# A change to a kernel

A Trainium2 kernel in raw Bass. Each change is traced through the code before it is run; then its result is given, and at the end why.

## The inputs

From the reference program:

~~~python
D_MODEL = 1024
BATCH = 1
SEQ = 512
DEPTH = 1
DEC_BATCH = 8
DEC_SEQ = 16
PAST_LEN = 256
CHUNK = 64
Q_BLOCK = 128
ROPE_THETA = 10000.0
EPS = 1e-6
RET_HEADS = 4
RET_DK = D_MODEL // RET_HEADS
RET_DV = 2 * RET_DK
RET_W_QK = RET_HEADS * RET_DK
RET_W_V = RET_HEADS * RET_DV
DIFF_HEADS = 8
DIFF_DH = D_MODEL // (2 * DIFF_HEADS)
DIFF_DV = 2 * DIFF_DH
DIFF_W_QK = DIFF_HEADS * 2 * DIFF_DH
DIFF_W_V = DIFF_HEADS * DIFF_DV
N_BRANCHES = 2
IN_COLS = 2 * RET_W_QK + 2 * RET_W_V + 2 * DIFF_W_QK + DIFF_W_V + N_BRANCHES * D_MODEL
N_GROUPS = 4
EXPERTS_PER_GROUP = 4
N_EXPERTS = N_GROUPS * EXPERTS_PER_GROUP
TOP_K = 2
D_EXPERT = 512
kernel_name = 'hybrid_retention_diffattn_hmoe_stream_step'
~~~

The reference program's inputs, by name, type and shape:

~~~text
x_prompt: float32 [1, 512, 1024]
x_sample: float32 [8, 16, 1024]
c_prompt: float32 [1, 1024]
c_sample: float32 [8, 1024]
cache_diff_k: float32 [1, 8, 256, 8, 128]
cache_diff_v: float32 [1, 8, 256, 8, 128]
state_ret: float32 [1, 8, 4, 256, 512]
w_ada: float32 [1, 1024, 6144]
b_ada: float32 [1, 6144]
norm1_g: float32 [1, 1024]
w_in: float32 [1, 1024, 11264]
diff_qnorm_g: float32 [1, 64]
diff_knorm_g: float32 [1, 64]
diff_lambda_q1: float32 [1, 64]
diff_lambda_k1: float32 [1, 64]
diff_lambda_q2: float32 [1, 64]
diff_lambda_k2: float32 [1, 64]
diff_subln_g: float32 [1, 128]
w_br_ret: float32 [1, 2048, 1024]
w_br_diff: float32 [1, 1024, 1024]
w_out: float32 [1, 1024, 1024]
norm2_g: float32 [1, 1024]
w_group: float32 [1, 1024, 4]
b_group: float32 [1, 4]
w_expert_router: float32 [1, 1024, 16]
b_expert: float32 [1, 16]
w1: float32 [1, 16, 1024, 512]
w3: float32 [1, 16, 1024, 512]
w2: float32 [1, 16, 512, 1024]
~~~

## The kernel

This version passes the check below. Parts that the changes do not touch are left out, as marked.

~~~python
import math
from contextlib import ExitStack
from typing import NamedTuple
import numpy as np
import concourse.bass as bass
from concourse import mybir
F32 = mybir.dt.float32
F32R = mybir.dt.float32r
I32 = mybir.dt.int32
BF16 = mybir.dt.bfloat16
ALU = mybir.AluOpType
ACT = mybir.ActivationFunctionType
AX = mybir.AxisListType.X
P = 128
# ... lines 15 to 27 left out
N_EXP = 16
# ... lines 29 to 33 left out
W = 512
# ... lines 35 to 37 left out
class Map:
    def __init__(self, nc, start, end):
        self.nc, self.at, self.end = nc, start, end
    def __call__(self, name, shape, dt, at=None):
        size = int(np.prod(shape[1:])) * 4
        off = self.at if at is None else at
        t = self.nc.alloc_sbuf_tensor_at(name, shape, dt, offset=off)
# ... lines 45 to 90 left out
class Order:
    def __init__(self, pieces, banks, jobs):
        self.piece, self.release, self.turn, self.done, self.job = {}, {}, {}, {}, {}
        for i, name in enumerate(pieces):
            for p in range(4):
                self.piece[name, p] = 4 * i + p
        before = [0] * NT
# ... lines 98 to 127 left out
        ad, sp = unit()
# ... lines 129 to 138 left out
def phase_r(nc, io, K):
# ... lines 140 to 146 left out
    with ExitStack() as ctx:
        sem = lambda name: K.semaphore("r_" + name)
        many = lambda name, n: [sem(f"{name}{i}") for i in range(n)]
        raw, lo, hi = K.ring
        S = nc.alloc_sbuf_tensor_at("r_S", [P, 8, RDV], F32, offset=K.wts_at + 32768)
        ada_raw = [nc.alloc_sbuf_tensor_at("a_raw0", [P, KT, W], F32, offset=K.wts_at + 32768)]
# ... lines 153 to 204 left out
        loaded, hi_done, lo_done, used = many("w_loaded", 4), sem("w_hi_done"), sem("w_lo_done"), sem("w_used")
# ... lines 206 to 216 left out
        weights = [name for name, p in o.piece if p == 0]
# ... lines 218 to 254 left out
        def _(sp):
# ... lines 256 to 260 left out
            def load_piece(name, p):
                n, h = o.piece[name, p], int(name[-1])
                if n >= 4:
                    sp.wait_ge(*uses[weights[n // 4 - 1], p])
                if name[:2] == "QK":
                    for c, col in enumerate((COL_RQ, COL_RK)):
                        src = w_in[p * 256:(p + 1) * 256, col + h * RDK:col + (h + 1) * RDK].rearrange("(k r) n -> r k n", k=2)
                        sp.dma_start(raw[:, p, :, c * RDK:(c + 1) * RDK], src).then_inc(loaded[p], 16)
                elif name[:2] == "BR":
                    sp.dma_start(raw[:, p], halves_of(io["w_br_ret"][0], h * RDV)[p]).then_inc(loaded[p], 16)
                else:
                    c0 = {"V": COL_RV + h * RDV, "G": COL_RG + h * RDV, "GR": COL_GATE + h * W, "DQ": COL_DQ, "DK": COL_DK}[name[:-1]]
                    sp.dma_start(raw[:, p], rows_of(w_in, c0)[p]).then_inc(loaded[p], 16)
# ... lines 274 to 410 left out
        def _(pool):
            def split_lo(name, p):
                pool.wait_ge(hi_done, o.piece[name, p] + 1)
                pool.tensor_tensor(lo[:, p], raw[:, p], hi[:, p].bitcast(F32), ALU.subtract).then_inc(lo_done, 1)
# ... lines 415 to 418 left out
            for name in weights:
                h = int(name[-1])
                for p in range(4 if name != "DK0" else 3):
                    split_lo(name, p)
                    if name[0] == "G" and name[1] != "R" and p == 0:
# ... lines 424 to 428 left out
                        for d in range(2):
                            diag = qz[:, d].rearrange("p b c -> p (b c)")
                            diag = bass.AP(tensor=diag.tensor, offset=diag.offset, ap=[list(diag.ap[0]), [2 * 32, 4], [32 + DEC_L, 2], [1, DEC_L]])
# ... lines 432 to 450 left out
        def _(act):
# ... lines 452 to 479 left out
            def split_hi(name, p):
                act.wait_ge(loaded[p], loads[name, p])
                act.activation(hi[:, p], raw[:, p], ACT.Copy).then_inc(hi_done, 1)
# ... lines 483 to 758 left out
        def _(pe):
# ... lines 760 to 808 left out
            def project(name, stat_hi, stat_lo, between):
                parts = [("", range(KT))] if name[:2] != "BR" else [("a", range(4)), ("b", range(4))]
                for part, ks in parts:
                    for k in ks:
# ... lines 813 to 815 left out
                        if kk == 0:
                            pe.wait_ge(lo_done, o.piece[name, p] + 1)
# ... lines 818 to 1016 left out
        self.out = ((248, 252, 256, 264, 272), (280, 282, 284, 286, 302))[i]
        self.bank = (((0, 1, 2, 0, 1), (2, 0, 1, 2, 0)), ((1,) * NT, (0, 1, 2, 0, 1)))[i]
        self.out_bank = ((1,) * NT, (0, 2, 0, 2, 1))[i]
    def unit(self, h, after):
        u = h - self.first - after
        return u // self.period if u >= 0 and u % self.period == 0 and u // self.period < UNITS else None
    def scored(self, h):
        return self.unit(h, 0)
    def combined(self, h):
        return self.unit(h, 2)
    def turned(self, h):
        return self.unit(h, 6)
    def valued(self, h):
        return self.unit(h, 8)
    def stream(self, h, after, every=4, count=DEC_B):
        b = h - self.cache - after
        return b // every if b >= 0 and b % every == 0 and b // every < count else None
    def keys_turned(self, h):
        return self.stream(h, 0)
    def s_scored(self, h):
        return self.stream(h, 3)
    def s_turned(self, h):
        return self.stream(h, 9)
    def s_valued(self, h):
        return self.stream(h, 17, 8, DEC_B // 2)
    def rows_squared(self, h, a):
        t = h - STEPS * RING_GROUPS.index(("K0", "V0", "K1", "V1")[2 * self.i + a]) - 2
        return t // 2 if 0 <= t < 2 * NT and t % 2 == 0 else None
    def rows_turned(self, h, a):
        return self.turns[a].index(h) if h in self.turns[a] else None
    def out_turned(self, h):
        return self.out.index(h) if h in self.out else None
def some(n):
    return n is not None
class Jobs:
    def __init__(self, halves):
        self.number, self.bank, self.turn = {}, {}, {}
        self.count = count = [0, 0, 0]
        def add(bank, *job):
            self.number[job], self.bank[job], self.turn[job] = len(self.number), bank, count[bank]
            count[bank] += 1
        for h in range(STEPS * len(DIFF_GROUPS)):
            for at in halves:
                i = at.i
                if some(at.scored(h)):
                    for m in (1, 0):
                        add(m, "S", i, at.scored(h), m)
                if some(at.valued(h)):
                    add(2, "P", i, at.valued(h))
                if some(at.s_valued(h)):
                    add(1, "V", i, at.s_valued(h))
                for a in range(2):
                    t = at.rows_turned(h, a)
                    if some(t):
                        add(at.bank[a][t], "T", i, a, t)
                if some(at.out_turned(h)):
                    add(at.out_bank[at.out_turned(h)], "O", i, at.out_turned(h))
                if some(at.turned(h)):
                    add(2, "A", i, at.turned(h))
                if some(at.s_turned(h)):
                    add(0, "B", i, at.s_turned(h))
                if some(at.keys_turned(h)):
                    add(0, "K", i, at.keys_turned(h), 0)
                    add(1, "K", i, at.keys_turned(h), 1)
                if some(at.s_scored(h)):
                    add(2, "C", i, at.s_scored(h))
RING, LEAD, EARLY, PIECES = 12, 4, 12, 12 * N_EXP
BIG = float(1 << 20)
def first_piece(kind, e):
    return {"W1": 12 * e - 4 if e else 0, "W3": 12 * e + (4 if e < N_EXP - 1 else 0), "W2": 12 * e + (12 if e < N_EXP - 2 else 16 if e < N_EXP - 1 else 8)}[kind]
class Experts:
    def __init__(self, nc, io, K, ctx, banks):
        self.io, self.K = io, K
        sem = lambda name: K.semaphore("m_" + name)
        many = lambda name, n: [sem(f"{name}{i}") for i in range(n)]
        base, hT, wt = K.phase_base, K.hT_at, K.wts_at
        piece = lambda name, at, dt=F32: nc.alloc_sbuf_tensor_at("m_" + name, [P, 2, W], dt, offset=at)
        row = lambda name, at: nc.alloc_sbuf_tensor_at("m_" + name, [P, D_MODEL], F32, offset=at)
        at = [base + 49152 + 4096 * p for p in range(3)] + [base + 88064]
        self.raw0 = [piece(f"raw_first{p}", at[p]) for p in range(4)]
        self.lo0 = [piece(f"lo_first{p}", at[p], F32R) for p in range(4)]
        self.hi0 = [piece(f"hi_first{p}", base + 4096 * p, F32R) for p in range(4)]
# ... lines 1099 to 1104 stand in the diff
        self.hi = [piece(f"hi{i}", hi_at[i], F32R) for i in range(RING)]
        sb = Map(nc, hT + 32768, hT + 40960)
        self.xe = [sb(f"m_xe{i}", [P, D_MODEL], F32) for i in range(2)]
        sb = Map(nc, wt + 32768, wt + 49152)
        self.xT = [[sb(f"m_xT{i}_{n}", [P, KT, P], F32R) for n in ("hi", "lo")] for i in range(2)]
        sb = Map(nc, wt + 32768, wt + 36864)
        last_aT = tuple(sb(f"m_aT_last_{n}", [P, 4, P], F32R) for n in ("hi", "lo"))
        sb = Map(nc, base + 32768, base + 40960)
        self.su = sb("m_su", [P, W], F32)
        self.aT_hi = sb("m_aT_hi", [P, 4, P], F32R)
        self.aT_lo = sb("m_aT_lo", [P, 4, P], F32R)
        self.aT = [(self.aT_hi, self.aT_lo)] * (N_EXP - 1)
        self.aT.append(last_aT)
        sb = Map(nc, base + 40960, base + 49152)
        self.yst = [sb(f"m_yst{i}", [P, D_MODEL], F32) for i in range(2)]
        sb = Map(nc, base + 61440, base + 71680)
        self.gt2 = sb("m_gt2", [P, 2, D_MODEL], F32)
        self.cf = sb("m_cf", [P, 5, 2, NT], F32)
        self.wv = sb("m_wv", [P, 2, NT], F32)
        self.ci = sb("m_ci", [P, 2, NT], I32)
        self.si = sb("m_si", [P, N_EXP], I32)
        self.prod = sb("m_prod", [P, 2, NT, N_EXP], F32)
        sb = Map(nc, K.after_small, K.sbuf_end)
        self.iota = sb("m_iota", [P, P], F32)
        self.posm = sb("m_posm", [P, NT, N_EXP], F32)
        self.tok_in = sb("m_tok_in", [P, NT, 2], F32)
        self.tok = nc.alloc_sbuf_tensor_at("m_tok", [P, NT, 2], BF16, offset=sb.at)
        assert sb.at + 32 <= K.sbuf_end
        self.oh = [nc.alloc_sbuf_tensor_at(f"m_oh{e}", [P, NT, P], BF16, offset=hi_at[6 + e // 3] + 1280 * (e % 3)) for e in range(N_EXP)]
        self.U, self.V, self.Y, self.T, self.AT, self.X = banks[0], banks[1], banks[2:4], banks[4:6], banks[6], banks[7]
        self.loaded0, self.hi0_done, self.lo0_done = many("first_loaded", 4), sem("first_hi_done"), sem("first_lo_done")
        self.loaded, self.hi_done, self.lo_done = many("loaded", RING), sem("hi_done"), sem("lo_done")
        self.used, self.rounds_done, self.posm_done = sem("pieces_used"), sem("rounds_done"), sem("places_done")
        self.oh_done, self.slots_done, self.slots_taken = map(sem, ("chosen", "slots_done", "slots_taken"))
        self.xe_zero, self.go, self.xe_in, self.consts, self.tok_done = sem("xe_zero"), sem("pool_goes_on"), many("xe_in", 2), sem("consts_in"), sem("tok_done")
        self.link = sem("dve_link")
        self.t_done, self.t_hi, self.t_lo, self.su_done, self.a_done, self.at_done, self.at_hi, self.at_lo = map(
            sem, ("x_turned", "x_hi", "x_lo", "su_done", "a_done", "a_turned", "a_hi", "a_lo"))
        self.y_taken, self.y_out, self.ci_done, self.gath = sem("y_taken"), many("y_out", 2), sem("rows_found"), many("gathered", NT)
        self.weighed, self.summed, self.gated, self.added_up = map(sem, ("weighed", "summed", "gated", "added_up"))
        self.gt2_in, self.out, self.stored, self.h2_out = sem("gt2_in"), sem("rows_out"), sem("round_stored"), sem("h2_out")
    def rounds(self, eng):
        eng.wait_ge(self.rounds_done, 1)
        return eng.value_load(self.K.rounds[0:1, 0:1], min_val=1, max_val=5)
    def source(self, n):
        if n < 4:
            w, e, p = "w1", 0, n
        else:
            e, i = (n - 4) // 12, (n - 4) % 12
            p = i % 4
            w = ("w3", "w1", "w2")[i // 4]
# ... lines 1156 to 1168 stand in the diff
    def piece_low(self, r, n):
        if n < 4:
            return self.lo0_done, n + 1
        return self.lo_done, r * (PIECES - 4) + n - 4 + 1
    def chosen(self, r, e):
        return self.oh_done, r * N_EXP + e + 1
    def rows_in(self, r, e):
        return self.xe_in[e % 2], r * (8 * N_EXP) + e // 2 * 16 + 16
    def y_stored(self, r, e):
        return self.y_out[e % 2], r * (8 * N_EXP) + e // 2 * 16 + 16
    def added(self, r, t):
        return self.added_up, r * NT + t + 1
    def list_taken(self, r, e):
        return self.slots_taken, r * 4 + (e if e < 2 else 2 if e < EARLY else 3) + 1
    def list_bank(self, e):
        return self.AT if e < 2 else self.X
    def steps(self):
        for m in range(PIECES):
            yield m, (m - 4) // 12, (m - 4) % 12
    def load_first(self, sp):
        for p in range(4):
            sp.dma_start(self.raw0[p][:], self.source(p)).then_inc(self.loaded0[p], 16)
    def run_sp(self, sp):
# ... lines 1192 to 1206 stand in the diff
                sp.wait_ge(*self.added(r, t))
                out = io["o_y_p"][0, t * P:(t + 1) * P] if t < NP_T else io["o_y_s"].rearrange("b l d -> (b l) d")
                sp.dma_start(out, self.K.x1[:, t]).then_inc(self.out, 16)
            sp.wait_ge(self.out, r * (NT * 16) + NT * 16)
            sp.sem_inc(self.stored, 1)
    def send_y(self, sp, r, e):
        sp.wait_ge(self.y_taken, r * (2 * N_EXP) + 2 * e + 2)
        sp.dma_start(self.io["yg"][e * P:(e + 1) * P], self.yst[e % 2][:]).then_inc(self.y_out[e % 2], 16)
    def run_pool(self, pool):
        R = self.rounds(pool)
        pool.wait_ge(self.xe_zero, 2)
        pool.wait_ge(self.h2_out, 16 * NT)
        with pool.Fori(0, R) as r:
            def fetch(e):
                pool.wait_ge(*self.list_taken(r, e))
                if e >= 2:
                    pool.wait_ge(self.t_done, r * (2 * N_EXP) + 2 * (e - 2) + 2)
                pool.sem_inc(self.go, 1)
                pool.indirect_dma_start(
                    out=self.xe[e % 2][:], out_offset=None, in_=self.io["xg"][0:NT * P, :],
                    in_offset=bass.IndirectOffsetOnAxis(ap=self.si[:, e:e + 1], axis=0),
                    bounds_check=NT * P - 1, oob_is_err=False).then_inc(self.xe_in[e % 2], 16)
            for e in range(N_EXP):
                fetch(e)
            pool.wait_ge(self.ci_done, r + 1)
            for e in range(N_EXP - 2, N_EXP):
                pool.wait_ge(*self.y_stored(r, e))
            pool.sem_inc(self.go, 1)
            for t in range(NT):
                for a in range(2):
                    pool.indirect_dma_start(
                        out=self.gx[a][t][:], out_offset=None, in_=self.io["yg"][:, :],
                        in_offset=bass.IndirectOffsetOnAxis(ap=self.ci[:, a, t:t + 1], axis=0),
                        bounds_check=N_EXP * CAP - 1, oob_is_err=False).then_inc(self.gath[t], 16)
    def run_act(self, act):
        R = self.rounds(act)
        with act.Fori(0, R) as r:
            def high_part(n):
                act.wait_ge(*self.piece_loaded(r, n))
                if n - RING >= 4:
                    act.wait_ge(*self.piece_used(r, n - RING))
                if n == 10:
                    act.wait_ge(self.slots_done, r * N_EXP + N_EXP)
                act.activation(self.hi[self.slot(n)][:], self.raw[self.slot(n)][:], ACT.Copy).then_inc(self.hi_done, 1)
            def take_x(e):
                for k in range(2):
                    act.wait_ge(self.t_done, r * (2 * N_EXP) + 2 * e + k + 1)
                    act.activation(self.xT[e % 2][0][:, 4 * k:4 * k + 4], self.T[k][:].rearrange("p (k c) -> p k c", c=P), ACT.Copy) \
                       .then_inc(self.t_hi, 1)
            def swish(e):
                act.wait_ge(*self.piece_used(r, first_piece("W1", e) + 3))
                if e:
                    act.wait_ge(self.at_done, r * N_EXP + e)
                act.activation(self.su[:], self.U[:], ACT.Silu).then_inc(self.su_done, 1)
            def take_y(e, j):
                act.wait_ge(*self.piece_used(r, first_piece("W2", e) + 2 * j + 1))
                if e >= 2:
                    act.wait_ge(*self.y_stored(r, e - 2))
                act.activation(self.yst[e % 2][:, j * W:(j + 1) * W], self.Y[j][:], ACT.Copy).then_inc(self.y_taken, 1)
            def take_a(e):
                act.wait_ge(self.at_done, r * N_EXP + e + 1)
                act.activation(self.aT[e][0][:], self.AT[:].rearrange("p (k c) -> p k c", c=P), ACT.Copy).then_inc(self.at_hi, 1)
            take_x(0)
            for m, e, i in self.steps():
                if m == 2:
                    take_x(1)
                if m == 4:
                    swish(0)
                if e >= 0:
                    if i == 0 and 0 < e < N_EXP - 1:
                        take_y(e - 1, 1)
                    if e < N_EXP - 1:
                        if i == 6:
                            take_a(e)
                        if i == 8:
                            swish(e + 1)
                            if e + 2 < N_EXP:
                                take_x(e + 2)
                        if i == 10 and e < N_EXP - 2:
                            take_y(e, 0)
# ... lines 1287 to 1294 left out
                if m + LEAD < PIECES:
# ... lines 1296 to 1301 left out
    def run_dve(self, dve, R, weigh):
        kind = lambda t: 0 if t < NP_T else 1
        with dve.Fori(0, R) as r:
# ... lines 1305 to 1309 left out
            def find_rows():
                ok, slot, inside, pos, eid = (self.cf[:, i] for i in range(5))
# ... lines 1312 to 1316 left out
                do(dve.scalar_tensor_tensor(slot, eid, float(CAP), pos, ALU.mult, ALU.add))
                do(dve.tensor_tensor(self.wv[:], self.K.wgt[:], ok, ALU.mult))
                dve.tensor_tensor(self.ci[:], slot, ok, ALU.mult).then_inc(self.ci_done, 1)
            def low_part(n):
                s = self.slot(n)
                dve.wait_ge(self.hi_done, r * (PIECES - 4) + n - 4 + 1)
                dve.tensor_tensor(self.lo[s][:], self.raw[s][:], self.hi[s][:].bitcast(F32), ALU.subtract).then_inc(self.lo_done, 1)
# ... lines 1324 to 1335 left out
            def multiply(e):
                dve.wait_ge(self.su_done, r * N_EXP + e + 1)
                dve.wait_ge(*self.piece_used(r, first_piece("W3", e) + 3))
# ... lines 1339 to 1355 left out
            for m, e, i in self.steps():
# ... lines 1357 to 1369 left out
                if m + LEAD < PIECES:
# ... lines 1371 to 1383 left out
    def run_pe(self, pe):
        K = self.K
        R = self.rounds(pe)
        with pe.Fori(0, R) as r:
# ... lines 1388 to 1414 left out
            def up(n, p, out, e):
                pe.wait_ge(*self.piece_low(r, n))
                hi, lo = (self.hi0[p], self.lo0[p]) if n < 4 else (self.hi[self.slot(n)], self.lo[self.slot(n)])
# ... lines 1418 to 1421 left out
            def down(e, p):
# ... lines 1423 to 1426 left out
                hi, lo = self.hi[self.slot(n)], self.lo[self.slot(n)]
# ... lines 1428 to 1470 left out
def phase_d(nc, io, K):
# ... lines 1472 to 1477 left out
    with ExitStack() as ctx:
        sem = lambda name: K.semaphore("d_" + name)
        many = lambda name, n: [sem(f"{name}{i}") for i in range(n)]
        raw, lo, hi = K.ring
# ... lines 1482 to 1489 left out
        at = sb.at
        qT0, kT0 = (sb(f"d_{n}T0", [P, HH, NT * P], F32) for n in "qk")
        sg = sb("d_sg", [P, NT, D_MODEL], F32, at=at)
        at = sb.at
        qT1, kT1 = (sb(f"d_{n}T1", [P, HH, NT * P], F32) for n in "qk")
        oT1 = [sb(f"d_oT1_{n}", [P, HH, NT * P], F32R, at=at + j * HH * NT * P * 4) for j, n in enumerate(("hi", "lo"))]
        at = sb.at
        v0 = sb("d_v0", [P, NT, W], F32)
        o1 = sb("d_o1", [P, NT, W], F32, at=at)
        at = sb.at
# ... lines 1500 to 1503 left out
        at = sb.at
# ... lines 1505 to 1519 left out
        at = K.phase_base + 8192
# ... lines 1521 to 1564 left out
        loaded, hi_done, lo_done, used = many("w_loaded", 4), sem("w_hi_done"), sem("w_lo_done"), sem("w_used")
# ... lines 1566 to 1605 left out
        def piece_used(eng, name, p):
            if p < 3:
                eng.wait_ge(used, 3 * group(name) + p + 1)
            else:
                bank_done(eng, name, NT - 1)
# ... lines 1611 to 1629 left out
        def _(sp):
            def load_piece(name, p):
                if group(name):
                    piece_used(sp, DIFF_GROUPS[group(name) - 1], p)
                sp.dma_start(raw[:, p], piece_source(name, p)).then_inc(loaded[p], 16)
# ... lines 1635 to 1733 left out
        def _(pool):
# ... lines 1735 to 1750 left out
            def low_part_out(p):
# ... lines 1752 to 1754 left out
                pool.tensor_tensor(lo[:, p], raw[:, p], hi[:, p].bitcast(F32), ALU.subtract).then_inc(lo_done, 1)
# ... lines 1756 to 1771 left out
        def _(act):
            def split_hi(name, p):
                act.wait_ge(loaded[p], 16 * (group(name) + (p == 3)))
                act.activation(hi[:, p], raw[:, p], ACT.Copy).then_inc(hi_done, 1)
# ... lines 1776 to 1951 left out
        def _(dve):
# ... lines 1953 to 2025 left out
                dve.tensor_scalar(o[i][:, t, h * P:(h + 1) * P], job_bank("P", i, u)[:, 0:P], sm[:, u % 4, 6:7], None, ALU.mult) \
# ... lines 2027 to 2070 left out
            def low_part(name, p):
                n = piece_number(name, p)
                dve.wait_ge(hi_done, n + 1)
                dve.tensor_tensor(lo[:, p], raw[:, p], hi[:, p].bitcast(F32), ALU.subtract).then_inc(lo_done, 1)
# ... lines 2075 to 2518 left out
def program(nc, io, stop=None):
    with ExitStack() as ctx:
# ... lines 2521 to 2529 left out
        K.ring = (nc.alloc_sbuf_tensor_at("ring_raw", [P, 4, 2, W], F32, offset=K.wts_at),
                  nc.alloc_sbuf_tensor_at("ring_lo", [P, 4, 2, W], F32R, offset=K.wts_at),
                  nc.alloc_sbuf_tensor_at("ring_hi", [P, 4, 2, W], F32R, offset=K.wts_at + 16384))
        sb.at = K.hT_at = K.wts_at + 49152
# ... lines 2534 to 2545 left out
INPUTS = ["x_prompt", "x_sample", "c_prompt", "c_sample", "cache_diff_k", "cache_diff_v", "state_ret", "w_ada", "b_ada",
          "norm1_g", "w_in", "diff_qnorm_g", "diff_knorm_g", "diff_lambda_q1", "diff_lambda_k1", "diff_lambda_q2",
          "diff_lambda_k2", "diff_subln_g", "w_br_ret", "w_br_diff", "w_out", "norm2_g", "w_group", "b_group",
          "w_expert_router", "b_expert", "w1", "w3", "w2"]
# ... lines 2550 to 2560 left out
    io = {name: nc.dram_tensor(name, a.shape, mybir.dt.from_np(a.dtype), kind="ExternalInput").ap() for name, a in arrays.items()}
# ... lines 2562 to 2566 left out
~~~

## The check

Each version is built for the chip and then run in the instruction-level simulator with its race detector on. The run must end, and the outputs must be finite and agree with the reference within bounds. A version can fail by a data race, a semaphore race, a deadlock, NaN or inf, wrong values, a read of memory that it has not written, or a refusal by the build. The simulator fills memory that was never written with NaN and refuses most reads of bytes that still belong to an earlier tile.

## Change 1, to the kernel above

~~~diff
--- before.py
+++ after.py
@@ -1099,6 +1099,7 @@
         at = [hT + 4096 * i for i in range(8)] + [wt + 4096 * i for i in range(4)]
         self.raw = [piece(f"raw{i}", at[i]) for i in range(RING)]
         self.lo = [piece(f"lo{i}", at[i], F32R) for i in range(RING)]
+        self.raw_pair = [nc.alloc_sbuf_tensor_at(f"m_raw_pair{i}", [P, 2, 2, W], F32, offset=at[2 * i]) for i in range(RING // 2)]
         self.gx = [[row(f"gx{a}_{t}", at[a * NT + t]) for t in range(NT)] for a in range(2)]
         hi_at = [wt + 16384 + 4096 * i for i in range(4)] + [base + 16384] + [base + 71680 + 4096 * i for i in range(4)] \
             + [base + 20480 + 4096 * i for i in range(3)]
@@ -1156,13 +1157,15 @@
             if n >= first_piece("W3", N_EXP - 1):
                 e, w = ((N_EXP - 1, "w3"), (N_EXP - 2, "w2"), (N_EXP - 1, "w2"))[(n - first_piece("W3", N_EXP - 1)) // 4]
             e += w == "w1"
-        if w == "w2":
-            return self.io[w][0, e, p % 2 * 256:p % 2 * 256 + 256, p // 2 * W:(p // 2 + 1) * W].rearrange("(k r) n -> r k n", k=2)
+        if n >= 4:
+            if w == "w2":
+                return self.io[w][0, e, :, p // 2 * W:(p // 2 + 1) * W].rearrange("(q k r) n -> r q k n", q=2, k=2)
+            return self.io[w][0, e, p * 256:(p + 2) * 256].rearrange("(q r k) n -> r q k n", q=2, k=2)
         return self.io[w][0, e, p * 256:(p + 1) * 256].rearrange("(r k) n -> r k n", k=2)
     def slot(self, n):
         return (n - 4) % RING
     def piece_loaded(self, r, n):
-        s, k = self.slot(n), (n - 4) // RING
+        s, k = self.slot(n) // 2 * 2, (n - 4) // RING
         return self.loaded[s], r * (16 * len(range(s + 4, PIECES, RING))) + 16 * k + 16
     def piece_used(self, r, n):
         return self.used, r * PIECES + n + 1
@@ -1192,15 +1195,15 @@
         io = self.io
         R = self.rounds(sp)
         with sp.Fori(0, R) as r:
-            for n in range(4, PIECES):
+            for n in range(4, PIECES, 2):
                 e = (n - 28) // 12
                 if n >= 28 and (n - 28) % 12 == 0:
                     self.send_y(sp, r, e)
                 if n == 8:
                     sp.wait_ge(*self.rows_in(r, 0))
                 if n - RING >= 4:
-                    sp.wait_ge(*self.piece_used(r, n - RING))
-                sp.dma_start(self.raw[self.slot(n)][:], self.source(n)).then_inc(self.loaded[self.slot(n)], 16)
+                    sp.wait_ge(*self.piece_used(r, n + 1 - RING))
+                sp.dma_start(self.raw_pair[self.slot(n) // 2][:], self.source(n)).then_inc(self.loaded[self.slot(n)], 16)
             for e in range(N_EXP - 2, N_EXP):
                 self.send_y(sp, r, e)
             for t in range(NT):
~~~

### Trace

1. The diff, hunk by hunk.
   - Hunk 1 adds six F32 tensors `raw_pair{i}`, `[P, 2, 2, W]`, at `at[2 * i]`, over the raw/lo ring.
   - Hunk 2 makes `source(n)` for n >= 4 return a two-piece `[128, 2, 2, 512]` source, and rounds `piece_loaded` down to the even slot's semaphore.
   - Hunk 3 makes the SP loop step by 2, wait for `piece_used(r, n + 1 - RING)`, and issue one DMA per pair with one increment of 16 on the even slot's `loaded`.

2. Addresses of the pairs. `at` is hT + 0, 4096, ..., 28672, then wt + 0, 4096, 8192, 12288. A raw piece is 2 * 512 * 4 = 4096 bytes, a pair 8192.
   - Pairs 0..3 start at hT + 0, 8192, 16384, 24576; the last ends at hT + 32768, exactly where `xe` begins.
   - Pairs 4 and 5 start at wt + 0 and wt + 8192; the last ends at wt + 16384, where `hi_at[0]` begins.
   - No pair straddles the hT/wt jump, because slots 8 and 9 form pair 4. No neighbour is touched.

3. Layout inside a pair. `raw_pair[j][:, q]` starts 4096 * q bytes into the pair, which is `raw[2j + q]`, with the same k and n order and the same F32 dtype. Each byte that ACT reads in `self.raw[self.slot(n)][:]` is written by the pair DMA. Only the handle differs; there is no new on-chip space, since all are fixed-offset aliases like `raw`/`lo`/`gx`.

4. Source rows for w1/w3. Old row for piece p: p*256 + 2r + k. New: the slice starts at p*256 and "(q r k)" gives q*256 + 2r + k. With q = 0 that is piece p; with q = 1 it is (p+1)*256 + 2r + k, piece p+1. For p = 2 the slice is 512:1024, inside D_MODEL = 1024.

5. Source rows for w2. Old: rows (p%2)*256 + k*128 + r, columns p//2 * 512. New: all 512 rows, "(q k r)" gives q*256 + k*128 + r, columns p//2 * 512. For p = 0, q = 0, 1 gives pieces 0 and 1, both in column block 0. For p = 2 it gives pieces 2 and 3, both in column block 1. The bytes match.

6. Can a pair straddle two weights or experts? n runs over 4, 6, ..., 190. i = (n-4) % 12 is even, so p = i % 4 is 0 or 2, and i // 4 is the same for i and i+1. The tail begins at `first_piece("W3", 15)` = 180, in groups of four 180, 184, 188: at n = 182, (182-180)//4 = 0 and p = 2; at n = 190, the index is 2 and p = 2. No pair crosses a boundary. For n < 4 `load_first` still reaches the old `(r k)` return with w = "w1", so removing the old w2 branch costs nothing there.

7. Are the DMA shapes legal? Both sides are [128, 2, 2, 512].
   - w1/w3 source strides are 1024, 131072, 512, 1. The last two merge into a run of 1024, leaving three dims.
   - w2 source strides are 1024, 262144, 131072, 1. The middle two merge into [131072, 4], again three dims.
   - The destination steps partitions only in dim 0 and is one run of 2048 elements. The Trainium skill's DMA page asks that later dims stay within a partition's row; they do. At about 4 runs per partition, the limit of 65,535 descriptors per engine is remote.

8. Semaphore counts. Slots 0..7 have 16 loads per round (4, 16, ..., 184 for slot 0), slots 8..11 have 15 (12, ..., 180). Even and odd members share the count, so `len(range(s + 4, PIECES, RING))` with even s is the number of pair loads.
   - n = 4 and n = 5: `loaded[0]` >= 16.
   - n = 100: (96) % 12 = 0, k = 8, so 144. n = 101 also gives 144, after the ninth DMA on slot 0.
   - n = 191: slot 7, s = 6, k = 15, so 256, the 16th increment (n = 190).
   - Round 1 starts at 256 for these and 240 for slots 8 and 10. It agrees.

9. Is a later increment on `loaded[s]` loose against ACT's wait for the odd piece? The load of n = 16 adds to `loaded[0]`, which ACT also awaits for piece 5. SP first waits for `piece_used(r, 5)`, value r*192 + 6. Piece 5 used means PE saw `lo_done` for 5, which follows DVE's `hi_done` wait, which follows ACT's activation, which stands behind ACT's `loaded[0]` wait. So two DMAs on one semaphore are never in flight together, the hazard that the Trainium skill's DMA page describes. Closed by the new `n + 1 - RING`.

10. Overwrite of ring bytes. The pair at n = 16 writes slots 0 and 1, last held by pieces 4 and 5 as raw and then lo. The counter reaching 6 covers both, and the readers of raw (ACT, DVE) precede `lo_done`. At n = 190 the wait is for piece 179, and slots 6 and 7 held 178 and 179. `hi` keeps its own `piece_used(r, n - RING)` wait in `high_part`. No access is left open.

11. Start conditions. n = 4 and n = 6 fill slots 0..3 with no wait, as the old 4..7 did; n == 8 is still visited and guards slots 4 and up. `send_y` tests n = 28, 40, ..., 184, all even. No gate was skipped by the step of 2.

12. Could the stricter wait deadlock? At step m ACT converts m + 4, whose pair has even start n at m + 4 or m + 3, needing piece m - 7 or m - 8 used. That lies behind PE's current position. At n = 28 + 12e SP waits for `take_y(e, 1)`, which needs piece 15 + 12e used; ACT reaches it at m = 16 + 12e, before converting 20 + 12e. Loads up to 27 + 12e are already issued. For e = 0 that is pieces up to 27 against a need of 19. Pool's `rows_in(r, 0)` path is unchanged. No cycle.

13. End of round. `gx` covers at[0..9], inside the pair area. Pool gathers after `y_stored` of experts 14 and 15, which follows every used piece and hence every load. SP begins round r + 1 only after `added(r, t)` for all five t and the `out` wait, so DVE has read `gx`.

14. Other users of `loaded` or `piece_loaded`. The printed ones are ACT's `high_part` and SP; `low_part` waits on `hi_done`. Some ACT, DVE and PE lines are left out and carry no evidence either way. Odd `loaded` semaphores stay at 0 and no printed wait names them.

15. Weighing. Addresses, source rows, counts and gates agree at first, middle and last trips. The riskiest new access is the pair DMA over the odd slot, whose previous piece could still be in use; `sp.wait_ge(*self.piece_used(r, n + 1 - RING))` closes it. The remaining doubt is the building of four-dim DMA patterns, which merge to three. The forecast is a pass.

Verdict before the run: it passes the check (chance of passing: 88 in 100).

### Result

The version read memory that it had not written, or went out of bounds.

~~~text
RuntimeError: Attempt to read data for sbuf tensor m_raw0_6044 (id: 133) accessed memory that's potentially conflicting with
  - m_raw_pair0_6068 (line 1102, 
~~~

## Trying a fix

The message, cut after "(line 1102,", says that a read through `m_raw0_6044` met bytes held by `m_raw_pair0_6068`; line 1102 is the added `self.raw_pair` allocation. The SP loop now writes pieces 4 and 5 through `raw_pair[0]`, so those bytes belong to that tensor. `high_part(4)` has slot 0 and still reads `self.raw[0]`. The addresses match, as step 3 computed, but the check goes by the tensor that wrote last. The changed `sp.dma_start` sets it off. `low_part` has the same slip in its subtraction. A repair must make both readers use the written tensor, keeping the paired DMA. `raw_pair[s // 2][:, s % 2]` names exactly slot s. Changing the DMA's destination instead would split the pair, since `raw{i}` holds one piece.

~~~diff
--- before.py
+++ after.py
@@ -1251,5 +1251,6 @@
                 if n == 10:
                     act.wait_ge(self.slots_done, r * N_EXP + N_EXP)
-                act.activation(self.hi[self.slot(n)][:], self.raw[self.slot(n)][:], ACT.Copy).then_inc(self.hi_done, 1)
+                s = self.slot(n)
+                act.activation(self.hi[s][:], self.raw_pair[s // 2][:, s % 2], ACT.Copy).then_inc(self.hi_done, 1)
             def take_x(e):
                 for k in range(2):
@@ -1324,5 +1325,5 @@
                 s = self.slot(n)
                 dve.wait_ge(self.hi_done, r * (PIECES - 4) + n - 4 + 1)
-                dve.tensor_tensor(self.lo[s][:], self.raw[s][:], self.hi[s][:].bitcast(F32), ALU.subtract).then_inc(self.lo_done, 1)
+                dve.tensor_tensor(self.lo[s][:], self.raw_pair[s // 2][:, s % 2], self.hi[s][:].bitcast(F32), ALU.subtract).then_inc(self.lo_done, 1)
             def choose(e):
                 dve.tensor_tensor(self.oh[e][:], bc(self.iota[:].unsqueeze(1), [P, NT, P]),
~~~

Both printed readers now name the tensor that the DMA wrote, with the same bytes and shape `[P, 2, W]`. The remaining risk is `lo[s]` taking one half of a pair while the other half is still raw; `K.ring` already overlays four-piece `raw` and `lo` tensors and converts them piece by piece, so ownership is likely kept by byte. Counts and space do not change. A left-out reader of `self.raw`, or a race that the stop hid, could still fail; a pass is likelier. Chance of passing: 87 in 100.

The patched version passed the check.

The pass confirms that both printed readers may read through `raw_pair`, and that taking one half of a pair into `lo[s]` while the other is still raw is accepted; no chip ran the patched version. The patch changes handles only: addresses, waits and the paired DMA are as before, so it quiets the check and gives up nothing. `self.raw` stays allocated with no printed reader. Neither edit was tested alone.

## Why change 1 failed

The rule comes from the message and the check's statement: most reads of bytes are refused unless they go through the tensor that holds them, whatever address another handle has. Before change 1, SP's load and the reads in `high_part` and `low_part` all went through `self.raw`, which kept these lines safe.

By the code, a chip would read the right bytes: slot s lies 4096 * (s % 2) into its pair, and ACT waits for the pair's full 16. This is the checker's objection only; no chip run shows it (not run).

The trace in hindsight. Step 3 went wrong. It saw the fact and dismissed it: "Only the handle differs; there is no new on-chip space, since all are fixed-offset aliases like `raw`/`lo`/`gx`." It assumed that equal addresses make two handles interchangeable. The aliases it cites do not support that: `lo` is written by DVE and read by PE as `lo`, and `gx` is gathered into under its own name. Setting the DMA's `self.raw_pair[...]` beside ACT's unchanged `self.raw[...]` would have shown the mismatch on the first piece.

Step 15 repeated the error by calling the pair DMA over the odd slot the riskiest access. Recounted, the source rows, the 16 and 15 loads per slot, the values 16, 144 and 256, and the gates of steps 4 to 12 hold, and the patched version, which keeps them, passed.

To carry over. When a change loads a buffer through a new tensor allocated over old ones, check that every reader uses that tensor or a view of it; matching addresses alone do not satisfy this simulator's ownership check.
